# A change to a kernel

A Trainium2 kernel in raw Bass. Each change is traced through the code before it is run; then its result is given, and at the end why.

## The inputs

From the reference program:

~~~python
D_MODEL = 1024
BATCH = 1
SEQ = 2048
DEPTH = 1
D_MIX = D_MODEL
DN_WIDTH = D_MIX // 2
DN_HEADS = 4
DN_HEAD_DIM = DN_WIDTH // DN_HEADS
DN_CONV = 4
DN_CHUNK = 64
CF_WIDTH = D_MIX - DN_WIDTH
CF_KERNEL = 31
IN_COLS = 4 * DN_WIDTH + 2 * DN_HEADS + 2 * CF_WIDTH
N_GROUPS = 8
EXPERTS_PER_GROUP = 8
N_EXPERTS = N_GROUPS * EXPERTS_PER_GROUP
TOP_K = 2
D_EXPERT = D_MODEL // 2
MOE_BLOCK = 128
EPS = 1e-6
N_MOD = 6
kernel_name = "hybrid_deltanet_conformer_hmoe_block"
F32 = jnp.float32
_drawn_inputs = setup_inputs
def setup_inputs(seed: int = 0) -> dict:
    key = jax.random.key(seed)
    ks = jax.random.split(key, 32)
    L, D = DEPTH, D_MODEL
    nrm = lambda k, shape, s: jax.random.normal(k, shape, F32) * s
    gain = lambda k, shape: 1.0 + 0.02 * jax.random.normal(k, shape, F32)
    dt = jnp.exp(jax.random.uniform(ks[7], (L, DN_HEADS), F32) * (math.log(0.1) - math.log(1e-3)) + math.log(1e-3))
    return {
        "x": nrm(ks[0], (BATCH, SEQ, D), 1.0),
        "c": nrm(ks[1], (BATCH, D), 1.0),
        "w_ada": nrm(ks[2], (L, D, N_MOD * D), 0.5 * D ** -0.5),
        "b_ada": nrm(ks[3], (L, N_MOD * D), 0.02),
        "norm_pre_mix": gain(ks[4], (L, D)),
        "norm_post_mix": gain(ks[5], (L, D)),
        "w_in": nrm(ks[6], (L, D, IN_COLS), D ** -0.5),
        "dn_conv_w": nrm(ks[8], (L, DN_CONV, 3 * DN_WIDTH), DN_CONV ** -0.5),
        "dn_a_log": jnp.log(jax.random.uniform(ks[9], (L, DN_HEADS), F32, 1.0, 16.0)),
        "dn_dt_bias": dt + jnp.log(-jnp.expm1(-dt)),
        "dn_norm_w": gain(ks[10], (L, DN_HEAD_DIM)),
        "cf_pw1_b": nrm(ks[11], (L, 2 * CF_WIDTH), 0.02),
        "cf_dw_w": nrm(ks[12], (L, CF_KERNEL, CF_WIDTH), CF_KERNEL ** -0.5),
        "cf_dw_b": nrm(ks[13], (L, CF_WIDTH), 0.02),
        "cf_ln_w": gain(ks[14], (L, CF_WIDTH)),
        "cf_ln_b": nrm(ks[15], (L, CF_WIDTH), 0.02),
        "w_out": nrm(ks[16], (L, D_MIX, D), D_MIX ** -0.5),
        "norm_pre_ffn": gain(ks[17], (L, D)),
        "norm_post_ffn": gain(ks[18], (L, D)),
        "w_router_group": nrm(ks[19], (L, D, N_GROUPS), D ** -0.5),
        "b_router_group": nrm(ks[20], (L, N_GROUPS), 0.01),
        "w_router_expert": nrm(ks[21], (L, D, N_EXPERTS), D ** -0.5),
        "b_router_expert": nrm(ks[22], (L, N_EXPERTS), 0.01),
        "w_gate": nrm(ks[23], (L, N_EXPERTS, D, D_EXPERT), D ** -0.5),
        "w_up": nrm(ks[24], (L, N_EXPERTS, D, D_EXPERT), D ** -0.5),
        "w_down": nrm(ks[25], (L, N_EXPERTS, D_EXPERT, D), D_EXPERT ** -0.5),
    }
def setup_inputs(seed=0):
    import zlib
    import numpy as np
    out = dict(_drawn_inputs(seed))
    spreads = {}
    factors = {'cf_ln_b': 2.693, 'norm_post_ffn': 8.0, 'b_router_expert': 2.887}
    for name, (base, spread) in spreads.items():
        noise = np.random.default_rng([zlib.crc32(name.encode()), seed]).standard_normal(out[name].shape)
        drawn = base * np.exp(spread * noise) if base else spread * noise
        out[name] = __import__('jax').numpy.asarray(drawn.astype(out[name].dtype))
    for name, factor in factors.items():
        out[name] = (out[name] * factor).astype(out[name].dtype)
    return out
~~~

## The kernel

This version passes the check below. Parts that the changes do not touch are left out, as marked.

~~~python
from contextlib import ExitStack
import numpy as np
import concourse.bass as bass
from concourse import mybir
from concourse.alu_op_type import AluOpType as ALU
P = 128
SEQ, D = 2048, 1024
NCH = SEQ // P
KD = D // P
HEADS, HD = 4, 128
DNW = HEADS * HD
CFW = D - DNW
CFG = CFW // P
DNT, CFT = 4, 31
QKVG = 3 * DNW // P
COL_Z, COL_BA, COL_CFA, COL_CFB = 3 * DNW, 4 * DNW, 4 * DNW + 2 * HEADS, 4 * DNW + 2 * HEADS + CFW
IN_COLS = COL_CFB + CFW
LEVELS = 7
# ... lines 19 to 21 left out
DE = 512
KE = DE // P
# ... lines 24 to 38 left out
CH_DWB = CH_CFW + CFG * CFT
CH_LNW, CH_LNB = CH_DWB + CFG, CH_DWB + 2 * CFG
CH_COLS = CH_DWB + 3 * CFG
C_ID, C_UI, C_US, C_LS, C_ONE, C_LV = 0, 1, 2, 3, 4, 5
# ... lines 43 to 51 left out
def build_setup(nc, ctx, t, dram):
    with ExitStack() as own:
# ... lines 54 to 86 left out
        def _(act):
# ... lines 88 to 99 left out
            act.dma_start(t.wout[:], dram["w_out"]).then_inc(w_in_loaded, 16)
# ... lines 101 to 124 left out
        def _(dve):
# ... lines 126 to 141 left out
            dve.tensor_copy(t.B1[:], cols[:, 0, :])
# ... lines 143 to 150 left out
def build_mixer(nc, t, dram):
    sems = []
    with ExitStack() as own:
# ... lines 154 to 158 left out
        xin = sb("xin", [P, D])
        junk = sb("junk", [P, D], BF16)
        hT = sb("hT", [P, KD, P])
        pre = sb("pre", [P, QKVG, DNT - 1 + P])
        cfpre = sb("cfpre", [P, CFG, CFT - 1 + P])
        cv = sb("cv", [P, QKVG, P])
        cvf = sb("cvf", [P, CFG, P])
        glut = sb("glut", [P, CFG, P])
        zg = sb("zg", [P, HEADS, HD])
# ... lines 168 to 174 stand in the diff
        kw, bv = sb("kw", [P, HEADS, HD]), sb("bv", [P, HEADS, HD])
        EU, KT, attnT = sb("EU", [P, HEADS, P]), sb("KT", [P, HEADS, P]), sb("attnT", [P, HEADS, P])
        Kl = [sb("Kl0", [P, HEADS, P]), sb("Kl1", [P, HEADS, P])]
# ... lines 178 to 180 left out
        lnsq = sq[:, 0:CFG, :]
        lnr = sb("lnr", [P, P])
        (ss0, rs0, ss1, rs1, ss2, rs2, v0, v1, v2) = (small[:, n:n + 1] for n in range(9))
# ... lines 184 to 196 left out
        pj = [ps("pj0_ps", [P, 4, P]), ps("pj1_ps", [P, 4, P])]
        misc = ps("misc_ps", [P, 512])
        b5, b6, b7 = (ps(f"dn{n}_ps", [P, HEADS, P]) for n in range(3))
        wideT = wide[:].rearrange("p (k c) -> p k c", k=KD)
        m_ssq, m_gate, m_ba = misc[:, 0:8], misc[:, 8:20], misc[:, 24:32]
        m_mean, m_var, m_lg = misc[:, 128:256], misc[:, 256:384], misc[:, 384:384 + NR]
        (x_loaded, x_ss, x_var, x_rstd, xn_ready, xnT_ps, hT_ready) = map(sem, (
            "x_loaded", "x_ss", "x_var", "x_rstd", "xn_ready", "xnT_ps", "hT_ready"))
        (cfa_ps, cfb_ps, q_ps, k_ps, v_ps, z_ps, ba_ps) = map(sem, (
            "cfa_ps", "cfb_ps", "q_ps", "k_ps", "v_ps", "z_ps", "ba_ps"))
        (cfa_evac, cfb_evac, q_evac, k_evac, v_evac, z_evac) = map(sem, (
# ... lines 208 to 210 left out
        (ba_biased, ba_neg, ba_exp, ba_ln, beta_den, softplus, g_ready, gU_ready, dec_ps, gates_ps,
         dec_exp, gates_exp, EU_ready, nbe_ready) = map(sem, (
            "ba_biased", "ba_neg", "ba_exp", "ba_ln", "beta_den", "softplus", "g_ready", "gU_ready",
            "dec_ps", "gates_ps", "dec_exp", "gates_exp", "EU_ready", "nbe_ready"))
        (qkv_act, qk_sq, kv_ps, ssq_ps, ssn_ready, rqk_ready, khat_ready, bv_ready, kw_ready, kdec_ready,
         khatT_ps, khatT_ready, kk_ps, attn_ps, KT_ready, attnT_ready) = map(sem, (
# ... lines 217 to 221 left out
        (wT_ps, nwT_ready, oS_ps, vn_ps, vn_ready, oa_ps, dS_ps, S_decayed, S_ready, o_step, o_ss, o_rs,
         o_gated, oT_ps, oT_ready) = map(sem, (
            "wT_ps", "nwT_ready", "oS_ps", "vn_ps", "vn_ready", "oa_ps", "dS_ps", "S_decayed", "S_ready",
            "o_step", "o_ss", "o_rs", "o_gated", "oT_ps", "oT_ready"))
        (mean_ps, xc_ready, xc_sq, var_ps, lnr_var, lnr_ready, cfn_ready, cf_ready) = map(sem, (
            "mean_ps", "xc_ready", "xc_sq", "var_ps", "lnr_var", "lnr_ready", "cfn_ready", "cf_ready"))
        (xr_loaded, mix_ps, mix_ss, mix_var, mix_rstd, mix_normed, x1_ready, x1_ss, x1_var, x1_rstd,
         h2n_ready, x1_out, h2n_out, h2T_ps, h2T_ready, lg_ps, lg_ready, lg_out, pstep, consts_set) = map(sem, (
            "xr_loaded", "mix_ps", "mix_ss", "mix_var", "mix_rstd", "mix_normed", "x1_ready", "x1_ss",
            "x1_var", "x1_rstd", "h2n_ready", "x1_out", "h2n_out", "h2T_ps", "h2T_ready", "lg_ps",
            "lg_ready", "lg_out", "pool_step", "consts_set"))
        ident = t.cst[:, C_ID, :]
        xd = dram["x"].rearrange("(n p) d -> n p d", p=P)
        x1d = dram["x1"].rearrange("(n p) d -> n p d", p=P)
        h2d = dram["h2"].rearrange("(n p) d -> n p d", p=P)
        def chunk(ap, i):
            return ap[bass.ds(i, 1)].rearrange("o p d -> (o p) d")
        ITEMS = ((COL_CFA, 1, cfa_ps, v_evac, 0), (COL_CFB, 0, cfb_ps, z_evac, 0),
                 (0, 1, q_ps, cfa_evac, 1), (DNW, 0, k_ps, cfb_evac, 1), (2 * DNW, 1, v_ps, q_evac, 1))
        block = own.enter_context(nc.Block())
        @block.sync
        def _(sp):
            def load_x(j):
                sp.wait_ge(xnT_ps, j)
                sp.dma_start(xin[:], chunk(xd, j)).then_inc(x_loaded, 16)
            def load_xr(i):
                sp.wait_ge(x1_out, 16 * i)
                sp.wait_ge(x1_rstd, i)
                sp.wait_ge(h2n_ready, i)
                sp.dma_start(x1[:], chunk(xd, i)).then_inc(xr_loaded, 16)
            def stores(i):
# ... lines 253 to 255 left out
                sp.dma_start(chunk(h2d, i), h2n[:]).then_inc(h2n_out, 16)
                sp.wait_ge(lg_ready, i + 1)
                sp.dma_start(chunk(dram["lg"], i), lgs[:]).then_inc(lg_out, 16)
            load_x(0)
            load_x(1)
            with sp.Fori(0, NCH - 2) as i:
                load_xr(i)
                load_x(i + 2)
                stores(i)
            for i in (NCH - 2, NCH - 1):
                load_xr(i)
                stores(i)
            sp.wait_ge(x1_out, 16 * NCH)
            sp.wait_ge(h2n_out, 16 * NCH)
            sp.wait_ge(lg_out, 16 * NCH)
        @block.tensor
# ... lines 272 to 280 stand in the diff
                    col, bank, written, reader, same = ITEMS[g // 4]
                    if g == 0:
                        pe.wait_ge(hT_ready, j + 1)
                    if g % 4 == 0:
                        pe.wait_ge(reader, j + same)
                    for k in range(KD):
                        mm = pe.matmul(pj[bank][:, g % 4, :], t.win[:, k, col + (g % 4) * P:col + (g % 4 + 1) * P],
                                       hT[:, k, :], start=(k == 0), stop=(k == KD - 1))
                    if g % 4 == 3:
                        mm.then_inc(written, 1)
            def project_z(j):
                pe.wait_ge(k_evac, j + 1)
                for k in range(KD):
                    mm = pe.matmul(pj[0][:].rearrange("p a b -> p (a b)"), hT[:, k, :], t.win[:, k, COL_Z:COL_Z + DNW],
# ... lines 295 to 300 stand in the diff
                mm.then_inc(ba_ps, 1)
            def decays(j):
                pe.wait_ge(gU_ready, j + 1)
                pe.wait_ge(oT_ready, j)
                pe.matmul(b7[:], t.cst[:, C_LS, :], gU[:], start=True, stop=True).then_inc(dec_ps, 1)
                pe.matmul(m_gate[:, 0:4], t.cst[:, C_UI, :], g4, start=True, stop=True)
                pe.matmul(m_gate[:, 4:8], t.cst[:, C_LS, :], g4, start=True, stop=True)
                pe.matmul(m_gate[:, 8:12], t.cst[:, C_ONE, :], g4, start=True, stop=True).then_inc(gates_ps, 1)
            def keys(i):
# ... lines 310 to 312 left out
                for h in range(HEADS):
                    pe.transpose(b5[:, h, :], qkvT[:, HEADS + h, :], ident)
                for h in range(HEADS):
# ... lines 316 to 322 stand in the diff
            def ln_mean(i):
                pe.wait_ge(cf_tap, CFT * (i + 1))
                pe.wait_ge(ssn_ready, i + 1)
                for g in range(CFG):
                    mm = pe.matmul(m_mean, t.cst[:, C_ONE, :], cvf[:, g, :], start=(g == 0), stop=(g == CFG - 1))
                mm.then_inc(mean_ps, 1)
            def ln_var(i):
                pe.wait_ge(xc_sq, i + 1)
                for g in range(CFG):
                    mm = pe.matmul(m_var, t.cst[:, C_ONE, :], lnsq[:, g, :], start=(g == 0), stop=(g == CFG - 1))
                mm.then_inc(var_ps, 1)
            def scores(i):
# ... lines 335 to 343 left out
            def level_p(i, l):
                pe.wait_ge(mask_done, i * LEVELS + l + 1)
                if l > 0:
                    pe.wait_ge(t_ready, i * (LEVELS - 1) + l)
# ... lines 348 to 352 left out
            def level_tn(i, l):
                pe.wait_ge(p_ready, i * LEVELS + l + 1)
                if l == 0:
                    pe.wait_ge(attnT_ready, i + 1)
                else:
                    pe.wait_ge(n_ready, i * LEVELS + l)
# ... lines 359 to 362 left out
                for h in range(HEADS):
                    mm = pe.matmul(b7[:, h, :], Pm[:, h, :], ident if l == 0 else N[:, h, :], start=True, stop=True)
                mm.then_inc(pn_ps, 1)
            def scan(i, j):
                pe.wait_ge(n_ready, LEVELS * (i + 1))
                pe.wait_ge(kw_ready, i + 1)
                for h in range(HEADS):
                    mm = pe.matmul(b5[:, h, :], kw[:, h, :], N[:, h, :], start=True, stop=True)
# ... lines 371 to 381 left out
                for h in range(HEADS):
                    mm = pe.matmul(b6[:, h, :], khat[:, h, :], vn[:, h, :], start=True, stop=True)
                mm.then_inc(dS_ps, 1)
                for h in range(HEADS):
                    mm = pe.matmul(b5[:, h, :], attnT[:, h, :], vn[:, h, :], start=True, stop=True)
                mm.then_inc(oa_ps, 1)
            def head_transposes(i):
                pe.wait_ge(o_gated, i + 1)
# ... lines 390 to 460 stand in the diff
                act.wait_ge(x_loaded, 16 * (j + 1))
                act.wait_ge(x_rstd, j)
                act.activation(junk[:], xin[:], ACT.Square, accum_out=ss0).then_inc(x_ss, 1)
            def front_hT(j):
# ... lines 465 to 479 stand in the diff
                    ins = act.activation(glut[:, g, :], pj[0][:, g, :], ACT.Tanh,
                                         bias=t.halfb[:, CFG + g:CFG + g + 1], scale=0.5)
                ins.then_inc(cfb_evac, 1)
            def front_qkv(j, n, written, evac):
                act.wait_ge(written, j + 1)
                if n == 0:
                    act.wait_ge(halo_dn, j + 1)
                bank = pj[1 - n % 2]
                act.copy(pre[:, 4 * n:4 * n + 4, DNT - 1:], bank[:]).then_inc(evac, 1)
            def front_z(j):
                act.wait_ge(z_ps, j + 1)
                act.wait_ge(o_gated, j)
                act.activation(zg[:], pj[0][:], ACT.Silu).then_inc(z_evac, 1)
            def front_gates(j):
                act.wait_ge(ba_neg, j + 1)
                act.wait_ge(beta_den, j)
                act.activation(e8, en, ACT.Exp).then_inc(ba_exp, 1)
                act.wait_ge(ba_exp, j + 1)
                act.activation(l4, e8[:, 4:8], ACT.Ln, bias=1.0).then_inc(ba_ln, 1)
            def front_decays(j):
                act.wait_ge(dec_ps, j + 1)
                act.wait_ge(attnT_ready, j)
                act.activation(EU[:], b7[:], ACT.Exp).then_inc(dec_exp, 1)
                act.wait_ge(gates_ps, j + 1)
                act.wait_ge(S_decayed, j)
                act.wait_ge(o_step, 2 * j)
                act.activation(ex, m_gate, ACT.Exp).then_inc(gates_exp, 1)
            def qkv(i):
                act.wait_ge(dn_tap, 12 * (i + 1))
# ... lines 509 to 516 stand in the diff
                act.copy(khatT[:], b5[:]).then_inc(khatT_ready, 1)
            def ln_square(i):
                act.wait_ge(xc_ready, i + 1)
                act.wait_ge(ssq_ps, i + 1)
                act.activation(lnsq, xc[:], ACT.Square).then_inc(xc_sq, 1)
            def ln_act(i):
                act.wait_ge(cfn_ready, i + 1)
                act.wait_ge(lg_ps, i)
                for g in range(CFG):
                    ins = act.activation(mixT[:, HEADS + g, :], xc[:, g, :], ACT.Silu,
                                         bias=t.chp[:, CH_LNB + g:CH_LNB + g + 1],
                                         scale=t.chp[:, CH_LNW + g:CH_LNW + g + 1])
                ins.then_inc(cf_ready, 1)
            def scan(i):
                act.wait_ge(wT_ps, i + 1)
                act.copy(nwT[:], b5[:]).then_inc(nwT_ready, 1)
                act.wait_ge(vn_ps, i + 1)
                act.copy(vn[:], b6[:]).then_inc(vn_ready, 1)
# ... lines 535 to 543 stand in the diff
                act.wait_ge(h2T_ps, i + 1)
                for k in range(KD):
# ... lines 546 to 588 stand in the diff
                pool.wait_ge(after, j + 1)
                pool.tensor_tensor(mid, src, eps_d, ALU.add).then_inc(var, 1)
                pool.wait_ge(var, j + 1)
                pool.tensor_tensor(dst, mid, hp[:, 0:1], ALU.pow).then_inc(done, 1)
            def front_rstd(j):
                pool.wait_ge(xn_ready, j)
                rsqrt_row(ss0, v0, rs0, x_ss, x_var, x_rstd, j)
            def front_z(j):
                pool.wait_ge(z_evac, j + 1)
                pool.tensor_tensor(zg[:], zg[:], over_heads(t.dnn[:], HEADS), ALU.mult).then_inc(z_ready, 1)
            def front_gU(j):
                pool.wait_ge(g_ready, j + 1)
                pool.wait_ge(p1_ps, LEVELS * j)
                pool.tensor_tensor(gU[:], over_heads(t.cst[:, C_UI, :], HEADS), over_cols(g4, P),
                                   ALU.mult).then_inc(gU_ready, 1)
            def front_EU(j):
                pool.wait_ge(dec_exp, j + 1)
                pool.tensor_tensor(EU[:], EU[:], over_heads(t.cst[:, C_UI, :], HEADS), ALU.mult).then_inc(EU_ready, 1)
            def keys(i):
                pool.wait_ge(ssn_ready, i + 1)
                pool.wait_ge(o_rs, i)
                pool.tensor_tensor(rqk, ssn, hp[:, 0:8], ALU.pow).then_inc(rqk_ready, 1)
                pool.wait_ge(khat_ready, i + 1)
                pool.wait_ge(nbe_ready, i + 1)
                pool.tensor_tensor(kw[:], khat[:], over_cols(nbe, P), ALU.mult).then_inc(kw_ready, 1)
            def key_decay(i):
                pool.wait_ge(khatT_ps, i + 1)
                pool.wait_ge(kw_ready, i + 1)
                pool.tensor_tensor(khat[:], khat[:], over_cols(ex[:, 4:8], P), ALU.mult).then_inc(kdec_ready, 1)
            def mask(i, l):
# ... lines 619 to 621 left out
                else:
                    pool.wait_ge(p1_ps, i * LEVELS + max(l - 1, 0))
                pool.tensor_tensor(Kl[l % 2][:], KT[:], over_heads(t.cst[:, C_LV + l, :], HEADS),
                                   ALU.mult).then_inc(mask_done, 1)
            def ln_rstd(i):
                pool.wait_ge(lnr_var, i + 1)
                pool.tensor_tensor(lnr[:], lnr[:], hp[:], ALU.pow).then_inc(lnr_ready, 1)
            def state(i):
                pool.wait_ge(vn_ps, i + 1)
                pool.wait_ge(oS_ps, i + 1)
                pool.tensor_tensor(S[:], S[:], over_cols(ex[:, 8:12], P), ALU.mult).then_inc(S_decayed, 1)
            def head_rstd(i):
# ... lines 634 to 645 left out
            pool.memset(eps_d, D * EPS)
            pool.memset(eps_hd2, HD * HD * EPS)
            pool.memset(S[:], 0.0)
# ... lines 649 to 662 stand in the diff
                ln_rstd(i)
                for l in range(2, LEVELS):
# ... lines 665 to 687 stand in the diff
                dve.wait_ge(x_rstd, j + 1)
# ... lines 689 to 695 stand in the diff
                else:
                    dve.wait_ge(v_evac, j)
                    dve.wait_ge(dn_tap, 12 * j)
                    dve.tensor_copy(pre[:, :, 0:DNT - 1], pre[:, :, P:P + DNT - 1]).then_inc(halo_dn, 1)
                    dve.wait_ge(cf_tap, CFT * j)
                    dve.tensor_copy(cfpre[:, :, 0:CFT - 1], cfpre[:, :, P:P + CFT - 1]).then_inc(halo_cf, 1)
            def front_glu(j):
                dve.wait_ge(cfa_evac, j + 1)
                dve.wait_ge(cfb_evac, j + 1)
                dve.wait_ge(halo_cf, j + 1)
                new = cfpre[:, :, CFT - 1:]
                dve.scalar_tensor_tensor(new, glut[:], 1.0, new, ALU.add, ALU.mult).then_inc(glu_done, 1)
            def cf_rounds(j, first, last):
                for r in range(first, last):
# ... lines 710 to 713 left out
                    else:
                        dve.wait_ge(cf_tap, j * CFT + r)
                    for g in range(CFG):
                        w = t.chp[:, CH_CFW + g * CFT + r:CH_CFW + g * CFT + r + 1]
                        src = cfpre[:, g, r:r + P]
                        if r == 0:
                            ins = dve.tensor_scalar(cvf[:, g, :], src, w, t.chp[:, CH_DWB + g:CH_DWB + g + 1],
                                                    ALU.mult, ALU.add)
                        else:
                            ins = dve.scalar_tensor_tensor(cvf[:, g, :], src, w, cvf[:, g, :], ALU.mult, ALU.add)
                    ins.then_inc(cf_tap, 1)
            def dn_conv(j, n, evac):
# ... lines 726 to 731 stand in the diff
                        dve.wait_ge(dn_tap, j * 12 + n * DNT + r)
                    for g in range(4 * n, 4 * n + 4):
                        w = t.chp[:, CH_DNW + g * DNT + r:CH_DNW + g * DNT + r + 1]
                        src = pre[:, g, r:r + P]
                        if r == 0:
                            ins = dve.tensor_scalar(cv[:, g, :], src, w, None, ALU.mult)
                        else:
                            ins = dve.scalar_tensor_tensor(cv[:, g, :], src, w, cv[:, g, :], ALU.mult, ALU.add)
                    ins.then_inc(dn_tap, 1)
            def front_ba(j):
                dve.wait_ge(ba_ps, j + 1)
                dve.wait_ge(ba_exp, j)
                dve.tensor_tensor(bal, m_ba, t.babias[:], ALU.add).then_inc(ba_biased, 1)
                dve.wait_ge(ba_biased, j + 1)
                dve.tensor_scalar(en[:, 0:4], bal[:, 0:4], -1.0, None, ALU.mult)
                dve.scalar_tensor_tensor(en[:, 4:8], bal[:, 4:8], -1.0, bal[:, 4:8], ALU.mult, ALU.min).then_inc(ba_neg, 1)
            def front_g(j):
# ... lines 749 to 757 left out
            def front_nbe(j):
                dve.wait_ge(gates_exp, j + 1)
                dve.wait_ge(g_ready, j + 1)
                dve.scalar_tensor_tensor(nbe, beta, -1.0, ex[:, 0:4], ALU.mult, ALU.mult).then_inc(nbe_ready, 1)
            def keys(i):
                dve.wait_ge(ssq_ps, i + 1)
                dve.tensor_scalar(ssn, m_ssq, EPS, None, ALU.add).then_inc(ssn_ready, 1)
            def khats(i):
                dve.wait_ge(kv_ps, i + 1)
                dve.wait_ge(g_ready, i + 1)
                dve.tensor_tensor(bv[:], b6[:], over_cols(beta, P), ALU.mult).then_inc(bv_ready, 1)
                dve.wait_ge(rqk_ready, i + 1)
                dve.wait_ge(dS_ps, i)
                dve.tensor_tensor(khat[:], b5[:], over_cols(rqk[:, 4:8], P), ALU.mult).then_inc(khat_ready, 1)
            def ln_center(i):
                dve.wait_ge(mean_ps, i + 1)
                dve.wait_ge(cf_ready, i)
                dve.scalar_tensor_tensor(xc[:], over_heads(m_mean, CFG), -1.0 / CFW, cvf[:], ALU.mult,
                                         ALU.add).then_inc(xc_ready, 1)
            def ln_eps(i):
                dve.wait_ge(var_ps, i + 1)
                dve.wait_ge(cfn_ready, i)
                dve.tensor_scalar(lnr[:], m_var, 1.0 / CFW, EPS, ALU.mult, ALU.add).then_inc(lnr_var, 1)
            def ln_scale(i):
                dve.wait_ge(lnr_ready, i + 1)
                dve.wait_ge(xc_sq, i + 1)
                dve.tensor_tensor(xc[:], xc[:], over_heads(lnr[:], CFG), ALU.mult).then_inc(cfn_ready, 1)
            def scores(i):
# ... lines 786 to 792 left out
            def level_p(i, l):
                dve.wait_ge(p1_ps, i * LEVELS + l + 1)
# ... lines 795 to 797 left out
                else:
                    dve.wait_ge(pn_ps, i * LEVELS + l)
                dve.tensor_tensor(Pm[:], b5[:], over_cols(beta, P), ALU.mult).then_inc(p_ready, 1)
            def level_t(i, l):
                if l < LEVELS - 1:
                    dve.wait_ge(tp_ps, i * (LEVELS - 1) + l + 1)
                    if l == 0:
                        dve.wait_ge(o_ss, i)
                    else:
                        dve.wait_ge(t_ready, i * (LEVELS - 1) + l)
                    dve.tensor_tensor(T[:], over_heads(ident, HEADS) if l == 0 else T[:], b6[:],
                                      ALU.subtract).then_inc(t_ready, 1)
            def level_n(i, l):
                dve.wait_ge(pn_ps, i * LEVELS + l + 1)
                if l == 0:
                    dve.wait_ge(vn_ps, i)
                else:
                    dve.wait_ge(n_ready, i * LEVELS + l)
                dve.tensor_tensor(N[:], over_heads(ident, HEADS) if l == 0 else N[:], b7[:],
                                  ALU.subtract).then_inc(n_ready, 1)
            def output(i):
                dve.wait_ge(oS_ps, i + 1)
                dve.wait_ge(mask_done, (i + 1) * LEVELS)
                dve.wait_ge(gates_exp, i + 1)
# ... lines 822 to 827 left out
                dve.tensor_tensor(o1[:], o1[:], b5[:], ALU.add).then_inc(o_step, 1)
                dve.wait_ge(o_step, 2 * i + 2)
                dve.wait_ge(p1_ps, (i + 1) * LEVELS)
# ... lines 831 to 833 left out
            def gate(i):
                dve.wait_ge(o_rs, i + 1)
                dve.tensor_tensor(o1[:], o1[:], over_cols(orr, P), ALU.mult).then_inc(o_scaled, 1)
                dve.wait_ge(z_ready, i + 1)
                dve.wait_ge(o_scaled, i + 1)
# ... lines 839 to 846 stand in the diff
                dve.tensor_tensor(x1[:], x1[:], h2n[:], ALU.add).then_inc(x1_ready, 1)
            def h2(i):
                dve.wait_ge(x1_rstd, i + 1)
                dve.wait_ge(x1_ready, i + 1)
                dve.tensor_scalar(h2n[:], x1[:], rs2, ROOT_D, ALU.mult, ALU.mult).then_inc(h2n_ready, 1)
            def logits(i):
                dve.wait_ge(lg_ps, i + 1)
# ... lines 854 to 860 stand in the diff
            dn_conv(0, 0, q_evac)
            dn_conv(0, 1, k_evac)
            dn_conv(0, 2, v_evac)
# ... lines 864 to 922 stand in the diff
    with ExitStack() as own:
        def sb(name, shape, dt=F32):
# ... lines 925 to 927 left out
        lg = sb("lg_all", [P, NCH, NR])
        ids0 = sb("ids0", [P, NCH, 2], I32)
        io8 = sb("io8", [P, 2, NG])
        iop = sb("iop", [P, 1])
        gm, gs, m1, m2, ix, ew, dk = (sb(n, [P, NCH]) for n in ("gm", "gs", "m1", "m2", "ix", "ew", "dk"))
        ge, eq, ohg, sel, oh1, oh2, sel2 = (sb(n, [P, NCH, NG]) for n in ("ge", "eq", "ohg", "sel", "oh1", "oh2", "sel2"))
        M1, M2, MM, CC, V = (sb(n, [P, NCH, NG, EPG]) for n in ("M1", "M2", "MM", "CC", "V"))
# ... lines 935 to 937 left out
        di, rowi = sb("di", [P, NCH], I32), sb("rowi", [P, NCH], I32)
        dest = sb("dest", [P, NCH, 2], U32)
# ... lines 940 to 943 left out
        rk = own.enter_context(nc.psum_tensor("rank_ps", [P, NCH * NE], F32))
# ... lines 945 to 953 left out
        def _(sp):
# ... lines 955 to 960 left out
            sp.wait_ge(scattered, 16 * 2 * NCH)
# ... lines 962 to 964 left out
        def _(pool):
# ... lines 966 to 973 left out
            pool.wait_ge(scattered, 16 * 2 * NCH)
# ... lines 975 to 996 left out
        def _(dve):
            count = [0]
            def then(ins):
                count[0] += 1
                ins.then_inc(step, 1)
# ... lines 1002 to 1080 left out
def build_experts(nc, r, t, dram):
    with ExitStack() as own:
# ... lines 1083 to 1091 left out
        hs, hT = two(sb, "hid", [P, DE]), two(sb, "hidT", [P, KE, P])
        y = two(sb, "y", [P, D])
        gcol, scol = two(sb, "gather_rows", [P, 1], U32), two(sb, "scatter_rows", [P, 1], U32)
        gu = [own.enter_context(nc.psum_tensor(f"gu{u}_ps", [P, D], F32)) for u in range(2)]
# ... lines 1096 to 1104 left out
        ident = t.cst[:, C_ID, :]
# ... lines 1106 to 1109 left out
        def _(sp):
            pairs = pairs_of(sp)
            landed = [sp.alloc_register("gate_up_landed"), sp.alloc_register("down_landed")]
            def load(i, u):
# ... lines 1114 to 1117 left out
                first = isinstance(i, int)
# ... lines 1119 to 1174 left out
        def _(pe):
# ... lines 1176 to 1199 left out
            def down(i, u, slot, half):
# ... lines 1201 to 1203 left out
                pe.wait_ge(yh_read, 4 * i + max(2 * u + half - 1, 0) if u or half else 4 * i)
# ... lines 1205 to 1227 left out
        def _(act):
            pairs = pairs_of(act)
            def x_evac(i, u):
                act.wait_ge(xT_ps[u], i + 1)
                act.wait_ge(up_ps[u], i)
                for k in range(KD):
                    ins = act.activation(xT[u][:, k, :], gu[u][:, k * P:(k + 1) * P], ACT.Identity,
                                         bias=t.B2[:, k:k + 1], scale=t.A2[:, k:k + 1])
                ins.then_inc(xT_ready[u], 1)
# ... lines 1237 to 1240 left out
            def hid_evac(i, u):
                act.wait_ge(hidT_ps[u], i + 1)
                act.wait_ge(yh_ps, 4 * i)
                act.copy(hT[u][:], hp[u][:]).then_inc(hidT_ready[u], 1)
# ... lines 1245 to 1254 left out
        def _(dve):
# ... lines 1256 to 1260 left out
            def y_evac(i, u, half):
                dve.wait_ge(yh_ps, 4 * i + 2 * u + half + 1)
                dve.wait_ge(y_out[u], 16 * i)
                dve.tensor_copy(y[u][:, half * 512:(half + 1) * 512], yp[half][:]).then_inc(yh_read, 1)
# ... lines 1265 to 1273 left out
def build_combine(nc, r, t, dram):
    with ExitStack() as own:
# ... lines 1276 to 1287 left out
        y_in, x_in, first, moe, ss_done, var_done, rs_done, scaled, added, stored = (two(sem, n) for n in (
# ... lines 1289 to 1326 left out
        def _(dve):
            dve.wait_ge(g2_in, 16)
            with dve.Fori(0, TURNS) as i:
                for u in range(2):
# ... lines 1331 to 1333 left out
                    dve.tensor_scalar(oo[u][:], yy[u][:, 0, :], w[:, 0:1], None, ALU.mult).then_inc(first[u], 1)
# ... lines 1335 to 1414 left out
~~~

## The check

Each version is built for the chip and then run in the instruction-level simulator with its race detector on. The run must end, and the outputs must be finite and agree with the reference within bounds. A version can fail by a data race, a semaphore race, a deadlock, NaN or inf, wrong values, a read of memory that it has not written, or a refusal by the build. The simulator fills memory that was never written with NaN and refuses most reads of bytes that still belong to an earlier tile.

## Change 1, to the kernel above

~~~diff
--- before.py
+++ after.py
@@ -168,7 +168,7 @@
         small = sb("small", [P, 96])
         qkvT = sb("qkvT", [P, QKVG, P])
         h2n = sb("h2n", [P, D])
-        sq = h2n[:].rearrange("p (g c) -> p g c", g=2 * HEADS)
+        sq = cv[:, 0:2 * HEADS, :]
         x1 = sb("x1", [P, D])
         mixT = sb("mixT", [P, KD, P])
         khat, khatT = sb("khat", [P, HEADS, HD]), sb("khatT", [P, HEADS, P])
@@ -272,9 +272,10 @@
         def _(pe):
             def front_transposes(j):
                 pe.wait_ge(xn_ready, j + 1)
-                pe.wait_ge(hT_ready, j)
+                pe.wait_ge(v_evac, j)
+                pe.wait_ge(z_evac, j)
                 for k in range(KD):
-                    mm = pe.transpose(wideT[:, k, :], xin[:, k * P:(k + 1) * P], ident)
+                    mm = pe.transpose(pj[1 - k // 4][:, k % 4, :], xin[:, k * P:(k + 1) * P], ident)
                 mm.then_inc(xnT_ps, 1)
             def project(j, first, last):
                 for g in range(first, last):
@@ -295,6 +296,8 @@
                                    start=(k == 0), stop=(k == KD - 1))
                 mm.then_inc(z_ps, 1)
                 pe.wait_ge(lnr_var, j)
+                if not isinstance(j, int) or j > 1:
+                    pe.wait_ge(lg_ready, j - 1)
                 for k in range(KD):
                     mm = pe.matmul(m_ba, hT[:, k, :], t.win[:, k, COL_BA:COL_BA + 2 * HEADS],
                                    start=(k == 0), stop=(k == KD - 1))
@@ -316,7 +319,7 @@
                     mm = pe.transpose(b6[:, h, :], qkvT[:, 2 * HEADS + h, :], ident)
                 mm.then_inc(kv_ps, 1)
                 pe.wait_ge(qk_sq, i + 1)
-                pe.wait_ge(lg_ready, i)
+                pe.wait_ge(gates_exp, i + 1)
                 for h in range(2 * HEADS):
                     mm = pe.matmul(m_ssq[:, h:h + 1], sq[:, h, :], t.cst[:, C_ONE, 0:1], start=True, stop=True)
                 mm.then_inc(ssq_ps, 1)
@@ -390,71 +393,80 @@
                 for h in range(HEADS):
                     mm = pe.transpose(b7[:, h, :], o1[:, h, :], ident)
                 mm.then_inc(oT_ps, 1)
-            def project_out(i, fronts):
-                pe.wait_ge(hT_ready, fronts)
-                pe.wait_ge(cf_ready, i + 1)
-                pe.wait_ge(oT_ready, i + 1)
+            def project_out(i, first, last):
+                if first:
+                    pe.wait_ge(cf_ready, i + 1)
+                    pe.wait_ge(h2T_ready, i)
+                else:
+                    pe.wait_ge(oT_ready, i + 1)
                 for half in range(2):
-                    for k in range(KD):
+                    for k in range(first, last):
                         mm = pe.matmul(wide[:, half * 512:(half + 1) * 512], mixT[:, k, :],
-                                       t.wout[:, k, half * 512:(half + 1) * 512], start=(k == 0), stop=(k == KD - 1))
-                mm.then_inc(mix_ps, 1)
-            def router(i, fronts):
+                                       t.wout[:, k, half * 512:(half + 1) * 512], start=(k == HEADS), stop=(k == HEADS - 1))
+                if not first:
+                    mm.then_inc(mix_ps, 1)
+            def router_transposes(i):
                 pe.wait_ge(h2n_ready, i + 1)
                 hv = h2n[:].rearrange("p (q k) -> p k q", k=KD)
                 for k in range(KD):
                     mm = pe.transpose(wideT[:, k, :], hv[:, k, :], ident)
                 mm.then_inc(h2T_ps, 1)
+            def router(i, lns):
                 pe.wait_ge(h2T_ready, i + 1)
-                pe.wait_ge(gates_exp, fronts)
+                pe.wait_ge(lnr_var, lns)
                 for k in range(KD):
                     mm = pe.matmul(m_lg, mixT[:, k, :], t.wr[:, k, :], start=(k == 0), stop=(k == KD - 1))
                 mm.then_inc(lg_ps, 1)
-            pe.wait_ge(consts_set, 1)
-            front_transposes(0)
-            project(0, 0, 20)
-            project_z(0)
-            decays(0)
-            with pe.Fori(0, NCH - 1) as i:
+            def turn(i, before, front, ahead):
                 j = i + 1
                 keys(i)
-                pe.wait_ge(h2T_ready, i)
-                front_transposes(j)
+                if front:
+                    project(j, 0, 4)
                 pe.wait_ge(khat_ready, i + 1)
                 for h in range(HEADS):
                     mm = pe.transpose(b5[:, h, :], khat[:, h, :], ident)
                 mm.then_inc(khatT_ps, 1)
                 ln_mean(i)
-                project(j, 0, 4)
+                if front:
+                    project(j, 4, 5)
                 scores(i)
+                if before:
+                    router_transposes(i - 1)
+                if front:
+                    project(j, 5, 7)
                 ln_var(i)
                 for l in range(LEVELS):
                     level_p(i, l)
-                    project(j, 4 + (16 * (2 * l)) // 14, 4 + (16 * (2 * l + 1)) // 14)
+                    if front:
+                        project(j, 7 + (13 * 2 * l) // 14, 7 + (13 * (2 * l + 1)) // 14)
                     level_tn(i, l)
-                    project(j, 4 + (16 * (2 * l + 1)) // 14, 4 + (16 * (2 * l + 2)) // 14)
+                    if front:
+                        project(j, 7 + (13 * (2 * l + 1)) // 14, 7 + (13 * (2 * l + 2)) // 14)
+                    if before and l == 0:
+                        router(i - 1, i + 1)
                 scan(i, j)
-                project_z(j)
+                if front:
+                    project_z(j)
+                if ahead:
+                    front_transposes(i + 2)
+                project_out(i, HEADS, KD)
                 head_transposes(i)
-                project_out(i, j + 1)
-                decays(j)
-                router(i, j + 1)
-            i = NCH - 1
-            keys(i)
-            pe.wait_ge(khat_ready, i + 1)
-            for h in range(HEADS):
-                mm = pe.transpose(b5[:, h, :], khat[:, h, :], ident)
-            mm.then_inc(khatT_ps, 1)
-            ln_mean(i)
-            scores(i)
-            ln_var(i)
-            for l in range(LEVELS):
-                level_p(i, l)
-                level_tn(i, l)
-            scan(i, i)
-            head_transposes(i)
-            project_out(i, NCH)
-            router(i, NCH)
+                project_out(i, 0, HEADS)
+                if front:
+                    decays(j)
+            pe.wait_ge(consts_set, 1)
+            front_transposes(0)
+            project(0, 0, 20)
+            project_z(0)
+            front_transposes(1)
+            decays(0)
+            turn(0, False, True, True)
+            with pe.Fori(1, NCH - 2) as i:
+                turn(i, True, True, True)
+            turn(NCH - 2, True, True, False)
+            turn(NCH - 1, True, False, False)
+            router_transposes(NCH - 1)
+            router(NCH - 1, NCH)
         @block.scalar
         def _(act):
             def front_ss(j):
@@ -465,15 +477,16 @@
                 act.wait_ge(xnT_ps, j + 1)
                 act.wait_ge(ba_ps, j)
                 for k in range(KD):
-                    ins = act.activation(hT[:, k, :], wideT[:, k, :], ACT.Identity, bias=t.B1[:, k:k + 1],
+                    ins = act.activation(hT[:, k, :], pj[1 - k // 4][:, k % 4, :], ACT.Identity, bias=t.B1[:, k:k + 1],
                                          scale=t.A1[:, k:k + 1])
                 ins.then_inc(hT_ready, 1)
-            def front_glu(j):
+            def front_glu_a(j):
                 act.wait_ge(cfa_ps, j + 1)
                 act.wait_ge(halo_cf, j + 1)
                 for g in range(CFG):
                     ins = act.activation(cfpre[:, g, CFT - 1:], pj[1][:, g, :], ACT.Identity, bias=t.halfb[:, g:g + 1], scale=0.5)
                 ins.then_inc(cfa_evac, 1)
+            def front_glu_b(j):
                 act.wait_ge(cfb_ps, j + 1)
                 act.wait_ge(glu_done, j)
                 for g in range(CFG):
@@ -509,8 +522,6 @@
                 act.wait_ge(oS_ps, i)
                 act.activation(qkvT[:], cv[:], ACT.Silu).then_inc(qkv_act, 1)
                 act.wait_ge(qkv_act, i + 1)
-                act.wait_ge(h2n_out, 16 * i)
-                act.wait_ge(h2T_ps, i)
                 act.activation(sq[:], qkvT[:, 0:2 * HEADS, :], ACT.Square).then_inc(qk_sq, 1)
             def khat_evac(i):
                 act.wait_ge(khatT_ps, i + 1)
@@ -535,9 +546,10 @@
             def heads(i):
                 act.wait_ge(oT_ps, i + 1)
                 act.copy(mixT[:, 0:HEADS, :], b7[:]).then_inc(oT_ready, 1)
-            def post(i):
+            def mix_squares(i):
                 act.wait_ge(mix_ps, i + 1)
                 act.activation(junk[:], wide[:], ACT.Square, accum_out=ss1).then_inc(mix_ss, 1)
+            def x1_squares(i):
                 act.wait_ge(x1_ready, i + 1)
                 act.activation(junk[:], x1[:], ACT.Square, accum_out=ss2).then_inc(x1_ss, 1)
             def h2(i):
@@ -546,43 +558,57 @@
                     ins = act.activation(mixT[:, k, :], wideT[:, k, :], ACT.Identity, bias=t.B2[:, k:k + 1],
                                          scale=t.A2[:, k:k + 1])
                 ins.then_inc(h2T_ready, 1)
+            def turn(i, before, front, ahead):
+                j = i + 1
+                if before:
+                    mix_squares(i - 1)
+                    x1_squares(i - 1)
+                khat_evac(i)
+                ln_square(i)
+                if front:
+                    front_glu_a(j)
+                if before:
+                    h2(i - 1)
+                if front:
+                    front_glu_b(j)
+                ln_act(i)
+                if front:
+                    front_qkv(j, 0, q_ps, q_evac)
+                    front_qkv(j, 1, k_ps, k_evac)
+                    front_qkv(j, 2, v_ps, v_evac)
+                scan(i)
+                if front:
+                    front_z(j)
+                if ahead:
+                    front_ss(i + 2)
+                    front_hT(i + 2)
+                if front:
+                    front_gates(j)
+                heads(i)
+                if front:
+                    front_decays(j)
+                    qkv(j)
             front_ss(0)
             front_hT(0)
-            front_glu(0)
+            front_glu_a(0)
+            front_glu_b(0)
             front_qkv(0, 0, q_ps, q_evac)
             front_qkv(0, 1, k_ps, k_evac)
             front_qkv(0, 2, v_ps, v_evac)
             front_z(0)
+            front_ss(1)
+            front_hT(1)
             front_gates(0)
             front_decays(0)
-            with act.Fori(0, NCH - 1) as i:
-                j = i + 1
-                qkv(i)
-                front_ss(j)
-                front_hT(j)
-                khat_evac(i)
-                ln_square(i)
-                front_glu(j)
-                ln_act(i)
-                front_qkv(j, 0, q_ps, q_evac)
-                front_qkv(j, 1, k_ps, k_evac)
-                front_qkv(j, 2, v_ps, v_evac)
-                scan(i)
-                front_z(j)
-                heads(i)
-                front_gates(j)
-                post(i)
-                front_decays(j)
-                h2(i)
-            i = NCH - 1
-            qkv(i)
-            khat_evac(i)
-            ln_square(i)
-            ln_act(i)
-            scan(i)
-            heads(i)
-            post(i)
-            h2(i)
+            qkv(0)
+            turn(0, False, True, True)
+            with act.Fori(1, NCH - 2) as i:
+                turn(i, True, True, True)
+            turn(NCH - 2, True, True, False)
+            turn(NCH - 1, True, False, False)
+            mix_squares(NCH - 1)
+            x1_squares(NCH - 1)
+            h2(NCH - 1)
         @block.gpsimd
         def _(pool):
             def rsqrt_row(src, mid, dst, after, var, done, j):
@@ -649,14 +675,13 @@
             pool.memset(pre[:, :, 0:DNT - 1], 0.0)
             pool.memset(cfpre[:, :, 0:CFT - 1], 0.0).then_inc(consts_set, 1)
             pool.wait_ge(consts_set, 1)
-            front_rstd(0)
-            front_z(0)
-            front_gU(0)
-            front_EU(0)
-            with pool.Fori(0, NCH - 1) as i:
+            def turn(i, before, front, ahead):
                 j = i + 1
-                front_rstd(j)
+                if before:
+                    rsqrt_row(ss1, v1, rs1, mix_ss, mix_var, mix_rstd, i - 1)
                 keys(i)
+                if before:
+                    rsqrt_row(ss2, v2, rs2, x1_ss, x1_var, x1_rstd, i - 1)
                 key_decay(i)
                 mask(i, 0)
                 mask(i, 1)
@@ -665,23 +690,24 @@
                     mask(i, l)
                 state(i)
                 head_rstd(i)
-                front_z(j)
-                front_gU(j)
-                rsqrt_row(ss1, v1, rs1, mix_ss, mix_var, mix_rstd, i)
-                rsqrt_row(ss2, v2, rs2, x1_ss, x1_var, x1_rstd, i)
-                front_EU(j)
-            i = NCH - 1
-            keys(i)
-            key_decay(i)
-            mask(i, 0)
-            mask(i, 1)
-            ln_rstd(i)
-            for l in range(2, LEVELS):
-                mask(i, l)
-            state(i)
-            head_rstd(i)
-            rsqrt_row(ss1, v1, rs1, mix_ss, mix_var, mix_rstd, i)
-            rsqrt_row(ss2, v2, rs2, x1_ss, x1_var, x1_rstd, i)
+                if ahead:
+                    front_rstd(i + 2)
+                if front:
+                    front_z(j)
+                    front_gU(j)
+                    front_EU(j)
+            front_rstd(0)
+            front_rstd(1)
+            front_z(0)
+            front_gU(0)
+            front_EU(0)
+            turn(0, False, True, True)
+            with pool.Fori(1, NCH - 2) as i:
+                turn(i, True, True, True)
+            turn(NCH - 2, True, True, False)
+            turn(NCH - 1, True, False, False)
+            rsqrt_row(ss1, v1, rs1, mix_ss, mix_var, mix_rstd, NCH - 1)
+            rsqrt_row(ss2, v2, rs2, x1_ss, x1_var, x1_rstd, NCH - 1)
         @block.vector
         def _(dve):
             def front_xn(j):
@@ -689,7 +715,7 @@
                 dve.wait_ge(x_ss, j + 1)
                 dve.tensor_scalar(xin[:], xin[:], rs0, ROOT_D, ALU.mult, ALU.mult).then_inc(xn_ready, 1)
             def front_halo(j):
-                if isinstance(j, int):
+                if isinstance(j, int) and j == 0:
                     dve.wait_ge(consts_set, 1)
                     dve.engine_nop().then_inc(halo_dn, 1)
                     dve.engine_nop().then_inc(halo_cf, 1)
@@ -726,6 +752,8 @@
                 dve.wait_ge(evac, j + 1)
                 if n == 0:
                     dve.wait_ge(qkv_act, j)
+                    dve.wait_ge(ssq_ps, j)
+                    dve.wait_ge(var_ps, j)
                     dve.wait_ge(halo_dn, j + 1)
                 for r in range(DNT):
                     if r > 0:
@@ -839,8 +867,8 @@
                 dve.tensor_tensor(o1[:], o1[:], zg[:], ALU.mult).then_inc(o_gated, 1)
             def post(i):
                 dve.wait_ge(mix_rstd, i + 1)
-                dve.wait_ge(xc_sq, i + 1)
-                dve.wait_ge(var_ps, i + 1)
+                dve.wait_ge(h2n_out, 16 * i)
+                dve.wait_ge(h2T_ps, i)
                 dve.scalar_tensor_tensor(h2n[:], wide[:], rs1, t.G1[:], ALU.mult, ALU.mult).then_inc(mix_normed, 1)
                 dve.wait_ge(mix_normed, i + 1)
                 dve.wait_ge(xr_loaded, 16 * (i + 1))
@@ -854,7 +882,50 @@
                 dve.wait_ge(lg_out, 16 * i)
                 dve.tensor_tensor(lgs[:], m_lg, t.rbias[:], ALU.add).then_inc(lg_ready, 1)
             o2_ready, o_scaled = sem("o2_ready"), sem("o_scaled")
+            def turn(i, before, front, ahead):
+                j = i + 1
+                keys(i)
+                if front:
+                    front_halo(j)
+                if before:
+                    post(i - 1)
+                khats(i)
+                ln_center(i)
+                if before:
+                    h2(i - 1)
+                scores(i)
+                ln_eps(i)
+                for l in range(LEVELS):
+                    r = 4 * (l - 1)
+                    level_p(i, l)
+                    if front and l > 0:
+                        cf_rounds(j, r, r + 2)
+                    level_t(i, l)
+                    level_n(i, l)
+                    if l == 0:
+                        ln_scale(i)
+                        if before:
+                            logits(i - 1)
+                        if front:
+                            front_glu(j)
+                    elif front:
+                        cf_rounds(j, r + 2, r + 4)
+                output(i)
+                if ahead:
+                    front_xn(i + 2)
+                if front:
+                    cf_rounds(j, 24, 27)
+                gate(i)
+                if front:
+                    front_ba(j)
+                    front_g(j)
+                    dn_conv(j, 0, q_evac)
+                    dn_conv(j, 1, k_evac)
+                    dn_conv(j, 2, v_evac)
+                    cf_rounds(j, 27, CFT)
+                    front_nbe(j)
             front_xn(0)
+            front_xn(1)
             front_halo(0)
             front_glu(0)
             cf_rounds(0, 0, CFT)
@@ -864,59 +935,14 @@
             front_ba(0)
             front_g(0)
             front_nbe(0)
-            with dve.Fori(0, NCH - 1) as i:
-                j = i + 1
-                keys(i)
-                front_xn(j)
-                khats(i)
-                ln_center(i)
-                front_halo(j)
-                scores(i)
-                ln_eps(i)
-                level_p(i, 0)
-                level_t(i, 0)
-                level_n(i, 0)
-                ln_scale(i)
-                level_p(i, 1)
-                level_t(i, 1)
-                level_n(i, 1)
-                front_glu(j)
-                for l in range(2, LEVELS):
-                    r = 6 * (l - 2)
-                    level_p(i, l)
-                    cf_rounds(j, r, r + 3)
-                    level_t(i, l)
-                    level_n(i, l)
-                    cf_rounds(j, r + 3, r + 6)
-                output(i)
-                cf_rounds(j, 30, CFT)
-                gate(i)
-                dn_conv(j, 0, q_evac)
-                dn_conv(j, 1, k_evac)
-                front_ba(j)
-                front_g(j)
-                post(i)
-                h2(i)
-                front_nbe(j)
-                dn_conv(j, 2, v_evac)
-                logits(i)
-            i = NCH - 1
-            keys(i)
-            khats(i)
-            ln_center(i)
-            scores(i)
-            ln_eps(i)
-            for l in range(LEVELS):
-                level_p(i, l)
-                level_t(i, l)
-                level_n(i, l)
-                if l == 0:
-                    ln_scale(i)
-            output(i)
-            gate(i)
-            post(i)
-            h2(i)
-            logits(i)
+            turn(0, False, True, True)
+            with dve.Fori(1, NCH - 2) as i:
+                turn(i, True, True, True)
+            turn(NCH - 2, True, True, False)
+            turn(NCH - 1, True, False, False)
+            post(NCH - 1)
+            h2(NCH - 1)
+            logits(NCH - 1)
     nc.clear_and_free_semaphores(sems)
     nc.all_engine_barrier()
 def build_routing(nc, r, t, dram):
~~~

### Trace

1. The diff in order.
 - `sq` moves from `h2n` to `cv[:, 0:8, :]`, and `lnsq` with it.
 - `front_transposes` writes the `pj` banks instead of `wide`, behind `v_evac` and `z_evac`.
 - `project_z` gains a `lg_ready` wait before `m_ba`.
 - PE `keys` replaces `lg_ready` with `gates_exp`.
 - `project_out` is split by k. `router` is split into transposes and matmuls.
 - PE, ACT, Pool and DVE each get a `turn` (first, loop 1..13, then 14 and 15). The post-mix work of chunk i-1 moves into turn i, and the front of chunk i+2 is started early.
 - ACT: `front_hT` reads `pj`, `front_glu` becomes `_a` and `_b`, `qkv` moves to the end of the previous turn and loses two `h2n` waits, and `post` is split.
 - DVE: `front_halo` tests `j == 0`, `dn_conv` gains waits on `ssq_ps` and `var_ps`, `post` waits on `h2n_out` and `h2T_ps`, and the prologue gains `front_xn(1)`.

2. Can the new `sq` in `cv` be overwritten while it is still read?
 - ACT reads `cv` for the Silu, waits `qkv_act, i + 1`, then writes the squares.
 - PE reads them and increments `ssq_ps`. `ln_square(i)` waits `ssq_ps, i + 1` before writing `lnsq`, which `ln_var` reads before `var_ps`.
 - The next writer is `dn_conv(j, 0)` with j = i+1. It waits `qkv_act, j`, `ssq_ps, j` and `var_ps, j`, so it follows all three.
 - For j = 0 every value is 0, and the first tap writes `cv` in full.

3. `front_transposes(j)` and the `pj` banks.
 - k 0..3 goes to `pj[1]` and k 4..7 to `pj[0]`. `front_hT` uses the same index.
 - In turn 5 the call is j = 7, after `project_z(6)`. It waits `v_evac >= 7` and `z_evac >= 7`, which are the reads of chunk 6.
 - `project(7, 0, ..)` then waits `hT_ready, 8`, which covers the ACT reads of both banks.
 - `hT` itself is protected by `ba_ps, j` in `front_hT`: 7 means that chunk 6's last `hT` reader has finished.

4. Does the shared `misc` bank stay exclusive?
 - `keys(i)` waits `gates_exp, i + 1`, and the earlier `gU_ready` wait follows the DVE read of `m_ba`.
 - `ln_mean` waits `ssn_ready`. `ln_var` waits `xc_sq`, which follows the read of `m_mean`. `router(i - 1, i + 1)` waits `lnr_var, i + 1`.
 - `m_ba` waits `lg_ready, j - 1`. In loop turn 1 that is 1, and the logits of chunk 0 give it. In turn 0, j is the int 1, so the wait is skipped and no logits exist yet.
 - The last router call follows `h2n_ready` 16, a DVE increment that comes after `logits(14)` on a queue the Trainium skill calls strict FIFO.

5. The split accumulation in `wide`.
 - The first call runs k = 4..7 with start at k = 4, in each half. The second runs k = 0..3 with stop at 3 and no start.
 - The Trainium skill's page on PSUM says that a start clears the bits of its own bank. What lies between the calls is `head_transposes` into `b7`, another bank, so both partial sums survive.
 - The previous contents of `wide` are released by `pe.wait_ge(h2T_ready, i)`.
 - `mixT[:, 4:8]` is written by `ln_act` after `lg_ps, i`, so the router has read it.

6. SP against the new turns.
 - The queue is `load_x(0)`, `load_x(1)`, then `load_xr(i)`, `load_x(i + 2)`, `stores(i)`. `load_x(1)` waits `xnT_ps >= 1`.
 - In turn 5, `front_ss(7)` needs `load_x(7)`, which stands behind `stores(4)`. Its `lg_ready >= 5` comes from DVE at level 0 of turn 5, before `front_xn(7)`. No cycle appears there.

7. The prologues need a hand run, because `front_xn(1)` was inserted first on DVE.
 - DVE: `front_xn(0)`, `front_xn(1)`, `front_halo(0)`, `front_glu(0)`, ...
 - ACT: `front_ss(0)`, `front_hT(0)`, `front_glu_a(0)`, `front_glu_b(0)`, three `front_qkv`, `front_z(0)`, `front_ss(1)`.
 - Pool: `front_rstd(0)`, `front_rstd(1)`, ...
 - PE: `front_transposes(0)`, `project(0, 0, 20)`, ...

8. Running the start.
 - SP loads x chunk 0, and ACT's `front_ss(0)` makes `x_ss` = 1. Pool makes `x_rstd` = 1. DVE's `front_xn(0)` makes `xn_ready` = 1.
 - PE transposes, so `xnT_ps` = 1. SP loads chunk 1, so `x_loaded` = 32. ACT's `front_hT(0)` makes `hT_ready` = 1. PE computes item 0, so `cfa_ps` = 1.
 - DVE is now in `front_xn(1)`: `dve.wait_ge(x_rstd, j + 1)` and `dve.wait_ge(x_ss, j + 1)` both ask for 2.
 - Pool is in `front_rstd(1)`. `xn_ready >= 1` holds, and `pool.wait_ge(after, j + 1)` asks for `x_ss >= 2`.
 - ACT is in `front_glu_a(0)`. `cfa_ps >= 1` holds, and `act.wait_ge(halo_cf, j + 1)` asks for `halo_cf >= 1`.

9. Can anything else raise `halo_cf` or `x_ss`?
 - For chunk 0, `halo_cf` is raised only by `dve.engine_nop().then_inc(halo_cf, 1)` in `front_halo(0)`, which stands behind `front_xn(1)` on DVE. The `consts_set` increment of Pool is a different semaphore.
 - `x_ss` gets its second increment only from the Square in `front_ss(1)`, and that stands behind `front_glu_a(0)` on ACT.
 - So ACT waits for DVE's `front_halo(0)`, and DVE waits for ACT's `front_ss(1)`, directly and through Pool's `x_rstd`. These are waits in each engine's own program order, so no timing breaks the cycle.
 - PE stalls too: `pe.wait_ge(reader, j + same)` for the q item needs `cfa_evac >= 1`, which ACT never gives.

10. Do the steady turns share this fault? In turn i, DVE runs `front_halo(i + 1)` near the start and `front_xn(i + 2)` after `output(i)`. ACT passes `front_glu_a(i + 1)` before `front_ss(i + 2)`, so that order agrees. Only the prologue is inverted.

11. Weighing. Steps 2 to 6 close on printed waits, and the unseen lines cannot supply the missing increment without a writer outside the shown functions. The cycle of step 9 is met on every schedule, within chunk 0 and before any output is stored. The forecast is a deadlock.

Verdict before the run: it deadlocks (chance of passing: 3 in 100).

### Result

The version deadlocked.

~~~text
DeadlockException: Deadlock detected!
simulate(): machine quiescent with 47 timeline(s) still parked — deadlock:
  core 0 I-2179: parked on SemWait { wait: SyncWait { sync_type: semaphore, id: 135, ant_name: Some("halo_cf"), wait_mode: sem_ge_imm, wait_value: Some(1), wait_reg: None }, receive_overhead_ns: 8 }
  core 0 I-2527: parked on SemWait { wait: SyncWait { sync_type: semaphore, id: 115, ant_name: Some("x_ss"), wait_mode: sem_ge_imm, wait_value: Some(2), wait_reg: None }, receive_overhead_ns: 35 }
  core 0 I-2799: parked on SemWait { wait: SyncWait { sync_type: semaphore, id: 117, ant_name: Some("x_rstd"), wait_mode: sem_ge_imm, wait_value: Some(2), wait_reg: None }, receive_overhead_ns: 11 }
  core 0 I-474: parked on SemWait { wait: SyncWait { sync_type: semaphore, id: 128, ant_name: Some("cfa_evac"), wait_mode: sem_ge_imm, wait_value: Some(1), wait_reg: None }, receive_overhead_ns: 29 }
[cut]
~~~

## Trying a fix

Step 9 found this cycle: ACT waits for `halo_cf` 1, Pool for `x_ss` 2, DVE for `x_rstd` 2, PE for `cfa_evac` 1; the rest is cut. The same slip recurs: DVE's `front_xn(i + 2)` precedes `gate(i)`, whose `o_gated` ACT's `front_z(j)` awaits before `front_ss(i + 2)`.

~~~diff
--- before.py
+++ after.py
@@ -912,9 +912,9 @@
                         cf_rounds(j, r + 2, r + 4)
                 output(i)
-                if ahead:
-                    front_xn(i + 2)
                 if front:
                     cf_rounds(j, 24, 27)
                 gate(i)
+                if ahead:
+                    front_xn(i + 2)
                 if front:
                     front_ba(j)
@@ -926,5 +926,4 @@
                     front_nbe(j)
             front_xn(0)
-            front_xn(1)
             front_halo(0)
             front_glu(0)
@@ -933,4 +932,5 @@
             dn_conv(0, 1, k_evac)
             dn_conv(0, 2, v_evac)
+            front_xn(1)
             front_ba(0)
             front_g(0)
~~~

`front_xn(1)` now follows the halo that ACT's path to `front_ss(1)` needs, and the convolutions, yet precedes `front_g(0)`, whose `ba_exp` comes behind `front_hT(1)`. In the turns `gate(i)` releases `front_z(j)` first, and `front_xn(i + 2)` still precedes `front_ba(j)`. No count or space changes. The remaining risk is a left-out wait: `scan(i, j)` now gets 16 in the last turn, where 15 was passed before. A pass is likely. Chance of passing: 77 in 100.

The patched version passed the check.

The run confirms that the three hunks together end the deadlock and give accepted outputs, in the simulator only, since the patched version was not run on a chip. No hunk was run alone. The patch cures the fault; it gives up only the early places of `front_xn(1)` in the prologue and of `front_xn(i + 2)` before `gate(i)`. Moving `front_ss(i + 2)` ahead of `front_z(j)` on ACT could mend the turns instead. That `front_g(0)` waits for `ba_exp` was a guess at left-out lines.

## Why change 1 failed

The rule comes from the code: each engine meets its waits in its own order, so a stage must not stand before the increment that its own producer chain needs. In the earlier kernel DVE ran only `front_xn(0)` before `front_halo(0)`; `front_xn(j)` for chunk 1 came inside the loop. The same rule holds for the turns: a stage of chunk i+2 on DVE may not stand before `gate(i)` while ACT waits for that gate before it feeds the stage. There the earlier loop had `front_ss(j)` and `front_xn(j)` near the start of the turn, ahead of `front_z(j)` and `gate(i)`. A chip would hang too (not run); the Trainium skill's "Debugging Trainium Hangs" names unsatisfiable semaphore waits as a cause.

The trace in hindsight. Step 10 is false. Steps 7 to 9 decided the forecast and hold. Step 10 blames the prologue alone. Its `front_halo` order is right, and the patched version keeps it, but it missed the `o_gated` wait in `front_z(j)`: from turn 0 on, ACT's `front_ss(i + 2)` stands behind a wait for `gate(i)`, which in the failing version stands behind `front_xn(i + 2)` on DVE. The failing run stopped before it could reach that second cycle, and no run shows it by itself. What steps 2 to 6 judge lies mostly beyond the first stall, so the deadlock hardly tested it; of that code the patched version changes only the place of `front_xn(i + 2)`, which still follows level 0 as in step 6, and it passes. Step 9 assumed no writer of `halo_cf` in left-out lines; the message agrees.

To carry over. When a software pipeline is deepened by inserting the next chunk's stage into an engine's prologue, run every engine's prologue by hand and check that the inserted wait does not stand before the increment that its own producer chain needs. Then do the same for one steady turn, with every wait of each stage in between.
